# A change to a kernel

A Trainium2 kernel in raw Bass. Each change is traced through the code before it is run; then its result is given, and at the end why.

## The inputs

From the reference program:

~~~python
D_MODEL = 1024
BATCH = 1
SEQ = 512
DEPTH = 2
CHUNK = 64
Q_BLOCK = 128
N_A_LAYERS = DEPTH // 2
N_B_LAYERS = DEPTH - N_A_LAYERS
A_HEADS = 8
A_HEAD_DIM = D_MODEL // (2 * A_HEADS)
B_HEADS = 16
B_HEAD_DIM = D_MODEL // B_HEADS
LEFT_CHUNKS = 8
BAND_CHUNKS = LEFT_CHUNKS + 1
MAX_REL_DIST = 256
D_FF = -(-8 * D_MODEL // (3 * 256)) * 256
ROPE_THETA = 10000.0
LN_EPS = 1e-5
SUBLN_EPS = 1e-5
DEEPNORM_ALPHA = (2 * DEPTH) ** 0.25
DEEPNORM_BETA = (8 * DEPTH) ** -0.25
N_META = 16
EPS = 1e-6
HG_HEADS = 4
HG_DIM = 128
HG_WIDTH = HG_HEADS * HG_DIM
RET_HEADS = 4
RET_DK = 32
RET_DV = 64
RET_QK_WIDTH = RET_HEADS * RET_DK
RET_V_WIDTH = RET_HEADS * RET_DV
ROPE_BASE = 10000.0
LRU_WIDTH = 256
LRU_BLOCKS = 4
LRU_BLOCK = LRU_WIDTH // LRU_BLOCKS
LRU_CONV = 4
LRU_C = 8.0
D_MIX = HG_WIDTH + RET_V_WIDTH + LRU_WIDTH
IN_COLS = sum(IN_SIZES)
IN_SPLITS = tuple(int(s) for s in np.cumsum(IN_SIZES)[:-1])
D_FF_2 = 2816
FFN_CONV = 3
_drawn_inputs = setup_inputs
def setup_inputs(seed=0):
    out = dict(first_inputs(seed))
    for name, value in second_inputs(seed + 1).items():
        if name != "x":
            out[name + "_2"] = value
    return out
def setup_inputs(seed=0):
    import zlib
    import numpy as np
    out = dict(_drawn_inputs(seed))
    spreads = {}
    factors = {'a_subln_g': 4.776,
     'b_rel_bias': 4.545,
     'hg_lb_logits_2': 8.0,
     'hg_norm_g_2': 4.875,
     'ret_norm_g_2': 6.869,
     'lru_gate_a_b_2': 64.0,
     'lru_gate_i_b_2': 33.25,
     'norm_ffn_g_2': 2.955,
     'ffn_conv_b_2': 5.587,
     'final_norm_g_2': 8.014,
     'lru_conv_b_2': 5.985}
    for name, (base, spread) in spreads.items():
        noise = np.random.default_rng([zlib.crc32(name.encode()), seed]).standard_normal(out[name].shape)
        drawn = base * np.exp(spread * noise) if base else spread * noise
        out[name] = __import__('jax').numpy.asarray(drawn.astype(out[name].dtype))
    for name, factor in factors.items():
        out[name] = (out[name] * factor).astype(out[name].dtype)
    return out
~~~

## The kernel

This version passes the check below. Parts that the changes do not touch are left out, as marked.

~~~python
import math
from contextlib import ExitStack
import numpy as np
import concourse.bass as bass
from concourse import mybir
D = 1024
T = 528
META = 16
FF = 2816
NF = FF // 128
ALPHA = 4.0 ** 0.25
RAW = 2
NS = 3
# ... lines 14 to 26 left out
    u, at = 3, 0
    for i, (name, slots) in enumerate(MIXER_TILES):
# ... lines 29 to 31 left out
def unit_plan():
    plan, first = [], {}
# ... lines 34 to 39 left out
        first[stage] = len(plan)
# ... lines 41 to 64 left out
    first["bo"] = len(plan)
# ... lines 66 to 68 left out
    for l in range(2):
# ... lines 70 to 73 left out
        for name, _ in MIXER_TILES:
# ... lines 75 to 85 left out
    at, n = {}, 0
# ... lines 87 to 89 left out
        at[name] = n
# ... lines 91 to 94 left out
class Counts:
    def __init__(self):
        self.value, self.counted = {}, False
# ... lines 98 to 101 left out
class Line:
    def __init__(self, counts, sem):
        self.counts, self.sem = counts, sem
    def begin(self, engine):
        self.engine, self.n, self.passed = engine, 0, {}
    def wait_ge(self, sem, value):
        if self.passed.get(id(sem), 0) < value:
            self.engine.wait_ge(sem, value)
            self.passed[id(sem)] = value
    def up(self, *event):
        self.n += 1
        if self.counts.counted:
            assert self.counts.value[event] == (self.sem, self.n), event
        else:
            assert event not in self.counts.value, event
            self.counts.value[event] = (self.sem, self.n)
        return self.sem, 1
class Blank:
    def __getattr__(self, name):
        return self
    def __call__(self, *args, **named):
        return self
class Weave:
    def __init__(self, slots, *works):
        self.works = [[w, n / slots, 0.0] for w, n in works]
    def slot(self):
        for w in self.works:
            w[2] += w[1]
            while w[2] >= 0.999:
                w[2] -= 1.0
                next(w[0], None)
    def finish(self):
        left = [w[0] for w in self.works]
        while left:
            left = [w for w in left if next(w, self) is not self]
class Threads:
    def __init__(self, *works):
        self.works = [[w, n, s0, s1, 0] for w, n, s0, s1 in works]
        self.at = 0
    def slot(self):
        self.at += 1
        for w in self.works:
            due = (self.at - w[2]) * w[1] // (w[3] - w[2])
            while w[4] < min(due, w[1]):
                w[4] += 1
                next(w[0], None)
    def slots(self, n):
        for _ in range(n):
            self.slot()
    def finish(self):
        for w in self.works:
            for _ in w[0]:
                pass
def mixer_threads(hgrn, lru, ret_scores, ret_values, lru_gate, ret_gate):
    return Threads((hgrn(0), 14, 1, 52), (hgrn(1), 14, 54, 96), (hgrn(2), 14, 98, 136), (hgrn(3), 14, 138, 184),
                   (lru(), 8, 10, 60), (ret_scores(), 6, 78, 114), (ret_values(), 8, 157, 187), (lru_gate(), 3, 172, 184),
                   (ret_gate(), 3, 188, 206))
def one(b):
    return [(512 * b, META, T)]
# ... lines 161 to 168 stand in the diff
    return [(a, b) for a, b in ((c0, min(c1, 264)), (max(c0, 264), c1)) if a < b]
HV = [(META, 264), (264, T)]
def tokens(s):
    first = (META - 2 if s == 6 else META) if s >= 6 else 0
# ... lines 173 to 184 left out
def build(nc, wts, xT, mT, pp, cst, cstm, tA, tR, causal, biasT, gates, out, spill):
    F = mybir.dt.float32
    R = mybir.dt.float32r
# ... lines 188 to 191 left out
    plan, first = unit_plan()
# ... lines 193 to 195 left out
    with ctx:
# ... lines 197 to 216 left out
        AH = [sb(f"AH{i}", [128, 4, 512], R, ph) for i in range(2)]
        AL = [sb(f"AL{i}", [128, 4, 512], R, ph) for i in range(2)]
        VN = sb("VN", [128, 4, 512], F, ph)
        OH = sb("OH", [128, 8, 512], R, ph)
        OL = sb("OL", [128, 8, 512], R, ph)
        cosA = sb("cosA", [128, 2, 512], F, ph)
        qraw = [sb(f"qraw{i}", [128, 512], F, ph) for i in range(2)]
# ... lines 224 to 229 left out
        OH2 = sb("OH2", [128, 8, 512], R, ph)
        OL2 = sb("OL2", [128, 8, 512], R, ph)
# ... lines 232 to 278 left out
        at = Counts()
# ... lines 280 to 304 left out
        def rope_buffers(g, n):
            i = (4 * g + n) % 3
            if i == 2:
                return tmp[2][:, 0:512], tmp[3][:, 0:512], i
            return qraw[i][:, :], qswap[i][:, :], i
# ... lines 310 to 316 left out
        def sp_program(nc, e):
# ... lines 318 to 320 left out
            for c in range(NU // 2):
                while swaps and swaps[0][0] + NS <= 2 * (c - RAW) + 1:
                    _, g, n = swaps.pop(0)
                    q, r, i = rope_buffers(g, n)
                    sp.wait_ge(*at("qraw", g, n))
# ... lines 326 to 383 left out
        def pe_program(nc, e):
# ... lines 385 to 390 left out
            def give(banks, *events):
                for b in banks:
                    free[b] = events
# ... lines 394 to 405 left out
            def early(u, regions, ver):
                pe.wait_ge(*at("wlo", u))
                pe.wait_ge(*at("wlo", u + 1))
                pe.wait_ge(*at("wlo", u + 2))
                for k in range(8):
                    pe.wait_ge(*at("xl", ver, k))
                    for n in range(3):
                        ins = part(u + n, k, regions[n], XH, XL, k, 0, k == 0, k == 7)
                        if k == 7:
                            ins.then_inc(*pe.up("unit", u + n))
# ... lines 416 to 434 left out
            def early_one(u, ver, between):
                take(0, 1, 2)
                early_halves(u, lambda n, hf: in_bank(n, *HV[hf]), ver, True, between)
# ... lines 438 to 482 left out
            def values_of(layer, g, u, slot):
                pe.wait_ge(*at("wlo", u))
                pe.wait_ge(*at("wlo", u + 1))
                for b in range(2):
                    take(b)
                    for k in range(8):
# ... lines 489 to 497 left out
                        elif k == 7:
                            ins.then_inc(*pe.up(*(("unit", u + 1) if b else ("vhalf", layer, g))))
                        slot(k)
# ... lines 501 to 506 left out
            def pair_a(p):
                def scores(n):
# ... lines 509 to 512 left out
                    hi, lo = AH[p % 2], AL[p % 2]
                    for j, (q, k) in enumerate(((lo, hi), (hi, lo), (hi, hi))):
# ... lines 515 to 548 left out
                for lane in range(2):
                    b0 = 2 + 2 * lane
                    pe.wait_ge(*at("osq", p, lane))
                    take(b0)
                    nc.tensor.matmul(bank(b0), ones_head, tmp[lane][:, 0:512], start=True, stop=True).then_inc(*pe.up("ams", p, lane))
                    give((b0,), ("aln", p, lane))
# ... lines 555 to 575 stand in the diff
                    take(*{a // 512 for a, _, _ in r})
                    for i, k in enumerate(ks):
                        pe.wait_ge(*at(*xev, k))
                        part(u + n, k, r, xh, xl, k, c0, i == 0, False)
                        work.slot()
                work.finish()
            def layer_norm(s, tiles, us, xh, xl, c0):
                last = len(us)
                for m in range(8 - last):
# ... lines 585 to 587 left out
                    tiles(m, one(b))
# ... lines 589 to 609 left out
                def beside(m, kt):
                    if last == 2:
                        if m == 6 and kt == 3:
                            mean(0)
                        elif m == 7 and kt == 2:
                            var(0, *range(8))
                    elif kt == 3:
                        mean(0)
                    elif kt == 11:
# ... lines 619 to 639 left out
                def between(phase, k):
# ... lines 641 to 656 left out
            def out_and_norm(s, u, work, oh, ol, ev):
                out_first(u, work, oh, ol, range(6), [one(ln_bank(s, m)) for m in range(3)], (ev,), META)
                def tiles(m, r):
                    if m < 3:
                        finish_tile(u + m, r, oh, ol, (6, 7), (ev,), META)
                    else:
                        tile(u + m, r, oh, ol, c0=META)
                return layer_norm(s, tiles, ((u + 6,), (u + 7,)), oh, ol, META)
# ... lines 665 to 675 left out
            def feed_forward(l, between):
                U = first[f"f{l}"]
                early_one(U, 1 + 2 * l, between)
                for n in range(2 * NF):
                    b = n % 4
                    if n >= 3:
                        take(b)
                        tile(U + n, one(b), XH, XL)
# ... lines 684 to 687 left out
            def group_b(g):
                def scores(n):
                    i, lane = n // 2, n % 2
                    b0, ke = 2 + 2 * lane, 128 * (n // 2 + 1)
                    pe.wait_ge(*at("bl", g, 2 + lane))
                    take(b0, b0 + 1)
                    hi, lo = BH[g % 2], BL[g % 2]
                    for j, (q, k) in enumerate(((lo, hi), (hi, lo), (hi, hi))):
# ... lines 696 to 711 left out
                def values(lane):
# ... lines 713 to 722 left out
                    give((b,), ("ol2", 2 * g + lane))
# ... lines 724 to 730 left out
                        yield
                for lane in range(2):
                    values(lane)
# ... lines 734 to 754 stand in the diff
                    p = m % 3
                    take(2 * p, 2 * p + 1)
# ... lines 757 to 777 left out
                def between(phase, k):
                    if phase == 0 and k == 3:
                        sums(1)
                return between if s < 7 else sums(1)
# ... lines 782 to 954 left out
            def idle(n):
                for _ in range(n):
                    yield
            def mixer(l, between):
                U = first[f"m{l}"]
                ver = 4 + 2 * l
                early_two(U, ver, between)
                for n, name in enumerate(("hf", "hq", "hg")):
                    give((2 * n, 2 * n + 1), (name, l, 0))
                works = mixer_threads(lambda h: hgrn(l, h), lambda: lru(l), lambda: ret_scores(l), lambda: ret_values(l), lambda: idle(3),
                                      lambda: idle(3))
                def slot(k):
                    works.slot()
                for i, name, u, _, _ in mixer_units():
                    p = i % 2
                    if name in WIDE:
                        wide_tokens(U + u, p, (name, l), slot)
                    else:
                        take(2 * p, 2 * p + 1)
                        tile(U + u, two(p), XH, XL, slot)
                        give((2 * p, 2 * p + 1), (name[:2], l, int(name[2])))
                UO = first[f"mo{l}"]
                out_first(UO, works, GH, GL, (0, 1, 2, 6, 7, 3), [pair_of(0, ver), pair_of(1, ver)], ("gl", l), 0)
# ... lines 978 to 984 left out
            def conv_glu(l, between):
                U = first[f"g{l}"]
                early_two(U, 5 + 2 * l, between)
# ... lines 988 to 992 left out
                    give((2 * p, 2 * p + 1), ("conv", l, n))
                UD = first[f"g{l}d"]
# ... lines 995 to 1005 stand in the diff
                rest = conv_glu(l, rest)
        def act_program(nc, e):
            act.begin(e)
            done = [0]
            def highs(upto):
                while done[0] <= min(upto, NU - 1):
# ... lines 1012 to 1017 left out
                    nc.scalar.activation(WH[:, u % NS, 0:length(u)], raw[:, u // 2 % RAW, a:a + length(u)], ACT.Copy
                                         ).then_inc(*act.up("whi", u))
            def pair_a(p):
                for n in range(10):
                    i, lane = n // 2, n % 2
                    b0, ke = 2 + 2 * lane, 128 * (n // 2 + 1)
                    if n < 8:
# ... lines 1025 to 1028 left out
                        elif p:
# ... lines 1030 to 1035 left out
                    if n >= 2:
# ... lines 1037 to 1040 left out
                        nc.scalar.activation(turned(aTs[lane], i),
                                             bank(6, 128 * i + 128).rearrange("p (j c) -> p j c", c=128), ACT.Copy
                                             ).then_inc(*act.up("aT", p, n - 2))
                    yield
                for lane in range(2):
                    act.wait_ge(*at("apv", p, lane))
                    if p:
                        act.wait_ge(*at("ol", 2 * p - 2 + lane))
# ... lines 1049 to 1056 left out
                for lane in range(2):
                    act.wait_ge(*at("anorm", p, lane))
                    nc.scalar.activation(OH[:, 2 * p + lane, :], tmp[lane][:, 0:512], ACT.Copy).then_inc(*act.up("oh", 2 * p + lane))
                    yield
            def layer_a():
                U = first["a"]
# ... lines 1063 to 1082 stand in the diff
                        else:
                            act.wait_ge(*at("lam2"))
# ... lines 1085 to 1102 stand in the diff
                for u in units:
                    highs(u + NS)
                top = units[-1] + NS
# ... lines 1106 to 1126 left out
                if s == 3:
# ... lines 1128 to 1134 left out
                    for m in range(8):
# ... lines 1136 to 1139 left out
                        elif m == 3:
                            highs(top + 3)
                        elif m == 4:
# ... lines 1143 to 1149 left out
                for m in range(8):
# ... lines 1151 to 1153 left out
                    elif m == 3:
                        highs(top + 4 - last)
                    elif m >= 5:
# ... lines 1157 to 1177 left out
            def feed(s, m, hf):
                a, b = tokens(s)[hf]
                act.wait_ge(*at("rnm", s, m, hf))
                nc.scalar.activation(XH[:, m, a:b], tmp[m % 4][:, a:b], ACT.Copy).then_inc(*act.up("xh", s + 1, m, hf))
            def feed_forward(l):
                U = first[f"f{l}"]
                for n in range(2 * NF):
# ... lines 1185 to 1187 left out
                    elif n == 0:
# ... lines 1189 to 1195 left out
                    if n % 2:
                        act.wait_ge(*at("mul", l, m))
                        nc.scalar.activation(HH[:, m, :], tmp[m % 4][:, 0:512], ACT.Copy).then_inc(*act.up("hh", l, m))
# ... lines 1199 to 1206 left out
            def group_b(g):
                for n in range(10):
                    if n < 8:
                        i, lane = n // 2, n % 2
                        s = stats(lane, i)
                        act.wait_ge(*at("bmax", g, n))
                        for hf in range(2):
                            q = pr(lane, i, hf)[:, 0:128 * (i + 1)]
                            nc.scalar.activation(q, q, ACT.Exp, bias=s[:, hf:hf + 1], accum_out=s[:, 2 + hf:3 + hf]
                                                 ).then_inc(*act.up("bexp", g, n, hf))
                    yield
                    for hf in range(2):
                        if n >= 2:
                            i, lane = (n - 2) // 2, n % 2
                            act.wait_ge(*at("bt", g, n - 2, hf))
                            if g:
                                act.wait_ge(*at("bpv", g - 1, lane))
                            nc.scalar.activation(turned(aTB[lane][hf], i),
                                                 bank(bank_t(g, hf), 128 * i + 128).rearrange("p (j c) -> p j c", c=128), ACT.Copy
                                                 ).then_inc(*act.up("bT", g, n - 2, hf))
                        yield
                for lane in range(2):
                    act.wait_ge(*at("bpv", g, lane))
                    nc.scalar.activation(OH2[:, 2 * g + lane, :], bank(3 + 2 * lane), ACT.Copy).then_inc(*act.up("oh2", 2 * g + lane))
                    yield
# ... lines 1232 to 1243 stand in the diff
                        if g >= 2:
                            act.wait_ge(*at("bs", g - 2, 7))
# ... lines 1246 to 1267 stand in the diff
                for m, us in enumerate(units[:8 - last]):
                    for u in us:
                        highs(u + NS)
# ... lines 1271 to 1293 left out
                for m in range(8):
# ... lines 1295 to 1299 left out
                    elif m == 4:
# ... lines 1301 to 1304 left out
            def hgrn(l, h):
                for _ in range(7):
# ... lines 1307 to 1312 left out
                for r in range(0, 128, 32):
                    nc.scalar.activation(scd[r:r + 32, :, r:r + 32], SD[r:r + 32, 0:128].rearrange("p (j c) -> p j c", c=32), ACT.Copy
# ... lines 1315 to 1317 left out
                for i, (r0, r1, c) in enumerate(((0, 32, 32), (64, 96, 96), (0, 64, 64))):
                    nc.scalar.activation(scd[r0:r1, :, c:c + r1 - r0], pb[r0:r1, :, c:c + r1 - r0], ACT.Copy
# ... lines 1320 to 1324 left out
                nc.scalar.activation(KT[:, 0:384], P[:, 2560:2944], ACT.Copy).then_inc(*act.up("hkt0", l, h))
                nc.scalar.activation(KT[0:16, 384:512], P[0:16, 2944:3072], ACT.Copy).then_inc(*act.up("hkt", l, h))
# ... lines 1327 to 1332 left out
                nc.scalar.activation(QAs[0][:, :], pair_bank(3), ACT.Copy).then_inc(*act.up("ho", l, h))
# ... lines 1334 to 1341 left out
                nc.scalar.activation(GH[:, h, :], tmp[2], ACT.Copy).then_inc(*act.up("gh", l, h))
# ... lines 1343 to 1362 left out
            def lru_gate(l):
                for n in range(2):
                    act.wait_ge(*at("la7", l, n))
                    nc.scalar.activation(GH[:, 6 + n, :], hseq[n], ACT.Copy).then_inc(*act.up("gh", l, 6 + n))
                    yield
                yield
            def ret_scores(l):
# ... lines 1370 to 1372 left out
                nc.scalar.activation(KTr[:, 0:384], P[:, 2560:2944], ACT.Copy).then_inc(*act.up("rkt0", l))
                nc.scalar.activation(KTr[0:16, 384:512], P[0:16, 2944:3072], ACT.Copy).then_inc(*act.up("rkt", l))
                yield
            def ret_values(l):
                yield
                yield
                for n in range(2):
                    act.wait_ge(*at("rpv", l, n))
                    act.wait_ge(*at("ht", l, 3))
                    nc.scalar.activation(ro[n][:, :], pair_bank(3), ACT.Copy).then_inc(*act.up("ro", l, n))
# ... lines 1383 to 1396 left out
            def ret_gate(l):
                for n in range(2):
                    act.wait_ge(*at("rgm", l, n))
                    nc.scalar.activation(GH[:, 4 + n, :], ro[n][:, :], ACT.Copy).then_inc(*act.up("gh", l, 4 + n))
                    yield
                yield
            def mixer(l):
# ... lines 1404 to 1420 left out
                def lx(u, p, n):
# ... lines 1422 to 1424 left out
                    nc.scalar.activation(LX[n][:, 3:T + 3], pair_bank(p), ACT.Copy).then_inc(*act.up("lx", l, n))
                def raw_head(name):
                    def evict(u, p, n):
                        act.wait_ge(*at("unit", u))
                        act.wait_ge(*at("lconv", l, n))
                        nc.scalar.activation(rraw[n], pair_bank(p), ACT.Copy).then_inc(*act.up(name, l, n))
# ... lines 1431 to 1439 left out
                def wide(name, u, p, slots):
                    dst, c = {"v0": (VI, 0), "v1": (VI, 256), "rv": (VR, 0)}[name]
                    for j, (b, n) in enumerate(((2 * p, 1), (2 * (1 - p), 0), (2 * p + 1, 3))):
                        works.slots(4 if j == 1 else 8)
                        act.wait_ge(*(at("unit", u + 1) if j == 2 else at(name, l, "part", j)))
                        if j == 1:
                            act.wait_ge(*at("vr0", l))
                            nc.scalar.activation(dst[0:META, 0, c:c + 256], P[0:META, 512 * b:512 * b + 256], ACT.Copy
                                                 ).then_inc(*act.up(name, l, j))
                        else:
                            nc.scalar.activation(dst[:, n:n + 2, c:c + 256], bank(b).rearrange("p (n c) -> p n c", c=256), ACT.Copy
                                                 ).then_inc(*act.up(name, l, j))
                evicts = {"hf": hf, "hq": hq, "hg": hg, "lx": lx, "rq": raw_head("rq"), "rk": raw_head("rk"), "rg": rg, "ly": ly}
                for n, evict in enumerate((hf, hq, hg)):
                    highs(U + n + NS)
                    evict(U + n, n, 0)
                works = mixer_threads(lambda h: hgrn(l, h), lambda: lru(l), lambda: ret_scores(l), lambda: ret_values(l), lambda: lru_gate(l),
                                      lambda: ret_gate(l))
                for i, name, u, _, slots in mixer_units():
                    if name in WIDE:
                        wide(name, U + u, i % 2, slots)
                        highs(U + u + 1 + NS)
                    else:
                        works.slots(slots)
                        evicts[name[:2]](U + u, i % 2, int(name[2]))
                        highs(U + u + NS)
                works.slots(12)
                works.finish()
                UO = first[f"mo{l}"]
                residual(4 + 2 * l, [(UO + m,) for m in range(8)], 2)
            def conv_glu(l):
                U = first[f"g{l}"]
                a0, a1 = tokens(4 + 2 * l)[0][0], tokens(5 + 2 * l)[0][0]
                for n in range(2 * NF):
# ... lines 1474 to 1488 left out
                    else:
                        act.wait_ge(*at("gmul", l, m))
                        nc.scalar.activation(GHH[:, m, a1:], tmp[2 * m % 4][:, a1:], ACT.Copy).then_inc(*act.up("ghh", l, m))
# ... lines 1492 to 1496 left out
            for k in range(8):
                act.wait_ge(x_loaded[k], 16)
                nc.scalar.activation(XH[:, k, C1], X[:, k, C1], ACT.Copy).then_inc(*act.up("xh", 0, k))
                if k in (1, 3):
                    highs((k + 1) // 2)
# ... lines 1502 to 1512 stand in the diff
                mixer(l)
                conv_glu(l)
# ... lines 1515 to 1517 left out
        def dve_program(nc, e):
            dve.begin(e)
            done = [0]
            def lows(upto):
                while done[0] <= min(upto, NU - 1):
                    u = done[0]
                    done[0] += 1
                    a = length(u - 1) if u % 2 else 0
                    dve.wait_ge(*at("whi", u))
                    nc.vector.tensor_tensor(WL[:, u % NS, 0:length(u)], raw[:, u // 2 % RAW, a:a + length(u)],
                                            WH[:, u % NS, 0:length(u)].bitcast(F), ALU.subtract).then_inc(*dve.up("wlo", u))
            def lam():
                lv = par("lam", 0, 256)
                dve.wait_ge(p_loaded, 16)
                nc.vector.tensor_tensor(qraw[0][:, 0:64], lv[:, 0:64], lv[:, 64:128], ALU.mult).then_inc(*dve.up("lam0"))
                nc.vector.tensor_tensor(qraw[0][:, 64:128], lv[:, 128:192], lv[:, 192:256], ALU.mult).then_inc(*dve.up("lam1"))
                dve.wait_ge(*at("lam1"))
                nc.vector.tensor_reduce(small[:, 0:2], qraw[0][:, 0:128].rearrange("p (a b) -> p a b", a=2), AX.X, ALU.add
# ... lines 1536 to 1541 left out
            def pair_a(p):
                def largest(n):
                    i, lane = n // 2, n % 2
                    b0, ke = 2 + 2 * lane, 128 * (n // 2 + 1)
                    both = P[:, 512 * b0:512 * b0 + 1024].rearrange("p (m c) -> p m c", m=2)[:, :, 0:ke]
                    dve.wait_ge(*at("as", p, n))
                    nc.vector.tensor_reduce(stats(lane, i)[:, 0:2], both, AX.X, ALU.max, negate=True).then_inc(*dve.up("amax", p, n))
                def difference(n):
                    i, lane = n // 2, n % 2
                    ke, s = 128 * (n // 2 + 1), stats(n % 2, n // 2)
                    q = pr(lane, i, 0)[:, 0:ke]
                    dve.wait_ge(*at("aexp", p, n))
                    nc.vector.reciprocal(s[:, 4:6], s[:, 2:4]).then_inc(*dve.up("ar", p, n))
                    dve.wait_ge(*at("ar", p, n))
                    nc.vector.tensor_tensor(s[:, 3:4], s[:, 5:6], small[:, 2:3], ALU.mult).then_inc(*dve.up("ar1", p, n))
                    nc.vector.tensor_scalar(q, q, s[:, 4:5], None, ALU.mult).then_inc(*dve.up("asc", p, n))
                    dve.wait_ge(*at("asc", p, n))
                    nc.vector.scalar_tensor_tensor(q, pr(lane, i, 1)[:, 0:ke], s[:, 3:4], q, ALU.mult, ALU.add).then_inc(*dve.up("adiff", p, n))
                for n in range(10):
                    if n < 8:
                        largest(n)
                    yield
                    if 1 <= n < 9:
                        difference(n - 1)
                    yield
                yield
                yield
                for lane in range(2):
                    dve.wait_ge(*at("ars", p, lane))
                    nc.vector.scalar_tensor_tensor(tmp[lane][:, 0:512], bank(3 + 2 * lane), small[:, 3:4], tmp[lane][:, 0:512],
                                                   ALU.mult, ALU.mult).then_inc(*dve.up("anorm", p, lane))
                    yield
                for lane in range(2):
                    h = 2 * p + lane
                    dve.wait_ge(*at("oh", h))
                    nc.vector.tensor_tensor(OL[:, h, :], tmp[lane][:, 0:512], OH[:, h, :].bitcast(F), ALU.subtract
                                            ).then_inc(*dve.up("ol", h))
                    yield
            def layer_a():
                U = first["a"]
                def rotate(g, n):
                    q, r, i = rope_buffers(g, n)
                    dve.wait_ge(*at("qraw", g, n))
                    dve.wait_ge(swapped[i], 64 * ((4 * g + n) // 3 + 1))
                    nc.vector.tensor_tensor(q, q, cosA[:, 0, :], ALU.mult).then_inc(*dve.up("ropec", g, n))
                    nc.vector.tensor_tensor(r, r, cosA[:, 1, :], ALU.mult).then_inc(*dve.up("ropes", g, n))
                    dve.wait_ge(*at("ropes", g, n))
                    nc.vector.tensor_tensor(q, q, r, ALU.add).then_inc(*dve.up("rope", g, n))
                def low_part(g, n):
# ... lines 1591 to 1610 stand in the diff
                        lows(u + NS)
                    dve.wait_ge(*at("unit", us[-1]))
# ... lines 1613 to 1626 left out
                    lows(us[-1] + NS)
# ... lines 1628 to 1746 left out
            def decays(l):
# ... lines 1748 to 1780 left out
                for i, n in enumerate((13, 11, 9, 7, 5, 3, 1)):
# ... lines 1782 to 1792 left out
            def group_b(g):
                def biased(n):
                    i, lane = n // 2, n % 2
                    ke, s, b0 = 128 * (i + 1), stats(lane, i), 2 + 2 * lane
                    k = 4 * lane + 2 * (i % 2)
                    both = X[:, k:k + 2, META:META + ke]
                    dve.wait_ge(*at("bs", g, n))
                    for hf in range(2):
                        dve.wait_ge(bias_loaded[2 * lane + hf], 16 * (g + 1))
                        if n >= 4:
                            dve.wait_ge(*at("bt", g, n - 4, hf))
                        elif g:
                            dve.wait_ge(*at("bt", g - 1, n + 4, hf))
                    nc.vector.tensor_tensor(both, P[:, 512 * b0:512 * b0 + 1024].rearrange("p (h c) -> p h c", h=2)[:, :, 0:ke],
                                            TM[:, 2 * lane:2 * lane + 2, 512 - ke:512], ALU.add).then_inc(*dve.up("badd", g, n))
                    dve.wait_ge(*at("badd", g, n))
                    nc.vector.tensor_reduce(s[:, 0:2], both, AX.X, ALU.max, negate=True).then_inc(*dve.up("bmax", g, n))
                def normal(n):
                    i, lane = n // 2, n % 2
                    s = stats(lane, i)
                    dve.wait_ge(*at("bexp", g, n, 1))
                    nc.vector.reciprocal(s[:, 4:6], s[:, 2:4]).then_inc(*dve.up("br", g, n))
                    dve.wait_ge(*at("br", g, n))
                    for hf in range(2):
                        q = pr(lane, i, hf)[:, 0:128 * (i + 1)]
                        nc.vector.tensor_scalar(q, q, s[:, 4 + hf:5 + hf], None, ALU.mult
                                                ).then_inc(*dve.up(*(("bnorm", g, n) if hf else ("bnorm0", g, n))))
                for n in range(10):
                    if n < 8:
                        biased(n)
                    yield
                    if 1 <= n < 9:
                        normal(n - 1)
                    yield
                    yield
                yield
                for lane in range(2):
                    t = 2 * g + lane
                    dve.wait_ge(*at("oh2", t))
                    nc.vector.tensor_tensor(OL2[:, t, :], bank(3 + 2 * lane), OH2[:, t, :].bitcast(F), ALU.subtract
                                            ).then_inc(*dve.up("ol2", t))
                    yield
            def layer_b():
                U = first["b"]
                def low_part(g, n):
                    dve.wait_ge(*at("bh", g, n))
# ... lines 1839 to 1870 stand in the diff
                    for u in us[:-1]:
                        lows(u + NS)
# ... lines 1873 to 1879 left out
                    lows(us[-1] + NS)
# ... lines 1881 to 1888 left out
                def beside():
                    if last == 1:
                        lows(top + 2)
# ... lines 1892 to 1896 left out
                lows(top + 1)
                rms_half(s, g0, 0, beside)
                lows(top + 4 - last)
                rms_half(s, g0, 1)
            def hgrn(l, h):
                lbv = lbvs[l]
                Q, K, A, B = Qs[h % 2], hK, hA, hB
                def prep(lev):
# ... lines 1905 to 1923 left out
                    elif lev:
# ... lines 1925 to 2100 left out
            def mixer(l):
                U = first[f"m{l}"]
                lows(U + 2 + NS)
                works = mixer_threads(lambda h: hgrn(l, h), lambda: lru(l), lambda: ret_scores(l), lambda: ret_values(l), lambda: lru_gate(l),
                                      lambda: ret_gate(l))
                due = U + 2
                for i, name, u, _, slots in mixer_units():
                    works.slots(2)
                    lows(due + NS)
                    works.slots(slots - 2)
                    due = U + u + 1 if name in WIDE else U + u
                works.slots(2)
                lows(due + NS)
                works.slots(10)
                works.finish()
                UO = first[f"mo{l}"]
                residual(4 + 2 * l, [(UO + m,) for m in range(8)], 2, pc["nffn"] + 8 * l)
            def conv_glu(l):
                U = first[f"g{l}"]
                a0, a1 = tokens(4 + 2 * l)[0][0], tokens(5 + 2 * l)[0][0]
                for n in range(2 * NF):
# ... lines 2122 to 2127 left out
                    if n == 0:
                        lows(U + NS)
# ... lines 2130 to 2138 left out
                    lows(U + n + NS)
# ... lines 2140 to 2144 left out
            lows(0)
            for k in range(8):
                dve.wait_ge(x_loaded[k], 16)
                dve.wait_ge(*at("xh", 0, k))
                nc.vector.tensor_tensor(XL[:, k, C1], X[:, k, C1], XH[:, k, C1].bitcast(F), ALU.subtract).then_inc(*dve.up("xl", 0, k))
                if k in (1, 3):
# ... lines 2151 to 2161 stand in the diff
                mixer(l)
                conv_glu(l)
        programs = (pe_program, act_program, dve_program, pool_program, sp_program)
# ... lines 2165 to 2167 left out
        at.counted = True
        block = ctx.enter_context(nc.Block())
        @block.sync
        def _(e):
            sp_program(nc, e)
        @block.gpsimd
        def _(e):
            pool_program(nc, e)
        @block.scalar
        def _(e):
            act_program(nc, e)
        @block.vector
        def _(e):
            dve_program(nc, e)
        @block.tensor
        def _(e):
# ... lines 2184 to 2219 left out
def pack_weights(w):
    plan, _ = unit_plan()
# ... lines 2222 to 2230 left out
    at, n = param_columns()
# ... lines 2232 to 2289 left out
~~~

## The check

Each version is built for the chip and then run in the instruction-level simulator with its race detector on. The run must end, and the outputs must be finite and agree with the reference within bounds. A version can fail by a data race, a semaphore race, a deadlock, NaN or inf, wrong values, a read of memory that it has not written, or a refusal by the build. The simulator fills memory that was never written with NaN and refuses most reads of bytes that still belong to an earlier tile.

## Change 1, to the kernel above

~~~diff
--- before.py
+++ after.py
@@ -161,8 +161,13 @@
 def two(p):
     a = 1024 * p + 248
     return [(a, 0, 264), (a + 264, 264, T)]
-def rope_slots(g):
-    return (15, 23, 31, 39) if g else (30, 32, 34, 39)
+def rope_slots(q):
+    for g in range(4):
+        for n, at in enumerate((-17, -9, -1, 7) if g else (-2, 0, 2, 7)):
+            if 48 * g + at == q:
+                yield g, n
+def attention_steps(g):
+    return 34 if g == 3 else 48
 def ln_bank(s, m):
     return (0, 1, 2 if s else 7)[m % 3]
 def segments(c0, c1):
@@ -555,21 +560,22 @@
                     yield
             def layer_a():
                 U = first["a"]
+                early(U, [one(0), one(1), one(2)], 0)
+                for n in range(3):
+                    give((n,), ("qraw", 0, n))
+                work = Threads()
+                def slot(k):
+                    work.slot()
                 for g in range(4):
-                    work = Weave(48, (pair_a(g - 1), 26)) if g else Weave(48)
-                    def slot(k):
-                        work.slot()
-                    if g == 0:
-                        early(U, [one(0), one(1), one(2)], 0)
-                        for n in range(3):
-                            give((n,), ("qraw", 0, n))
-                    for n in range(3 if g == 0 else 0, 4):
+                    for n in range(0 if g else 3, 4):
                         b = bank_a(g, n)
                         take(b)
                         tile(U + 6 * g + n, one(b), XH, XL, slot)
                         give((b,), ("qraw", g, n))
+                    work.finish()
+                    work = Threads((pair_a(g), 26, 10, attention_steps(g)))
                     values_of(0, g, U + 6 * g + 4, slot)
-                    work.finish()
+                return work
             def out_first(u, work, xh, xl, ks, regions, xev, c0):
                 for n, r in enumerate(regions):
                     pe.wait_ge(*at("wlo", u + n))
@@ -734,21 +740,22 @@
                     yield
             def layer_b(between):
                 U = first["b"]
+                early_one(U, 2, between)
+                for n in range(3):
+                    give((n,), ("bl", 0, n))
+                work = Threads()
+                def slot(k):
+                    work.slot()
                 for g in range(4):
-                    work = Weave(48, (group_b(g - 1), 33)) if g else Weave(48)
-                    def slot(k):
-                        work.slot()
-                    if g == 0:
-                        early_one(U, 2, between)
-                        for n in range(3):
-                            give((n,), ("bl", 0, n))
-                    for n in range(3 if g == 0 else 0, 4):
+                    for n in range(0 if g else 3, 4):
                         b = bank_a(g, n)
                         take(b)
                         tile(U + 6 * g + n, one(b), XH, XL, slot)
                         give((b,), ("bl", g, n))
+                    work.finish()
+                    work = Threads((group_b(g), 33, 3, attention_steps(g)))
                     values_of(1, g, U + 6 * g + 4, slot)
-                    work.finish()
+                return work
             def residual(s, tiles, us, xh, xl):
                 last = len(us)
                 for m in range(8 - last):
@@ -995,11 +1002,11 @@
                 return residual(5 + 2 * l, lambda m, r: down(UD, m, r, GHH, GHL, "ghl", l, 0), (range(UD + 21, UD + 24),), GHH, GHL)
             pe.wait_ge(c_loaded, 16)
             pe.wait_ge(*at("mask3"))
-            layer_a()
-            rest = out_and_norm(0, first["ao"], Weave(18, (pair_a(3), 26)), OH, OL, "ol")
+            work = layer_a()
+            rest = out_and_norm(0, first["ao"], work, OH, OL, "ol")
             rest = feed_forward(0, rest)
-            layer_b(rest)
-            rest = out_and_norm(2, first["bo"], Weave(18, (group_b(3), 33)), OH2, OL2, "ol2")
+            work = layer_b(rest)
+            rest = out_and_norm(2, first["bo"], work, OH2, OL2, "ol2")
             rest = feed_forward(1, rest)
             for l in range(2):
                 rest = mixer(l, rest)
@@ -1063,20 +1070,19 @@
                 nc.scalar.preload_act_table_set("natural_log_exp_and_others")
                 act.wait_ge(*at("lam2"))
                 nc.scalar.activation(small[:, 0:2], small[:, 0:2], ACT.Exp).then_inc(*act.up("lam3"))
-                def high_part(g, k):
-                    for n, at_k in enumerate(rope_slots(g)):
-                        if k == at_k + 1:
-                            act.wait_ge(*at("rope", g, n))
-                            if g >= 2:
-                                act.wait_ge(*at("as", g - 2, 7))
-                            nc.scalar.activation(AH[g % 2][:, n, :], rope_buffers(g, n)[0], ACT.Copy).then_inc(*act.up("ah", g, n))
+                def high_parts(q):
+                    for g, n in rope_slots(q - 1):
+                        act.wait_ge(*at("rope", g, n))
+                        if g >= 2:
+                            act.wait_ge(*at("as", g - 2, 7))
+                        nc.scalar.activation(AH[g % 2][:, n, :], rope_buffers(g, n)[0], ACT.Copy).then_inc(*act.up("ah", g, n))
+                work = Threads()
                 for g in range(4):
-                    work = Weave(48, (pair_a(g - 1), 26)) if g else Weave(48)
                     for n in range(4):
                         if g or n == 3:
                             for k in range(8):
                                 work.slot()
-                                high_part(g, 8 * n + k)
+                                high_parts(48 * g - 32 + 8 * n + k)
                         act.wait_ge(*at("unit", U + 6 * g + n))
                         if 4 * g + n >= 3:
                             act.wait_ge(*at("al", *divmod(4 * g + n - 3, 4)))
@@ -1085,18 +1091,23 @@
                         nc.scalar.activation(rope_buffers(g, n)[0], bank(bank_a(g, n)), ACT.Copy, scale=0.125 if n < 2 else 1.0
                                              ).then_inc(*act.up("qraw", g, n))
                         highs(U + 6 * g + n + NS)
+                    work.finish()
+                    work = Threads((pair_a(g), 26, 10, attention_steps(g)))
                     if g >= 2:
                         act.wait_ge(*at("apv", g - 2, 1))
                     vc = 256 * (g % 2)
                     for b in range(2):
                         for k in range(8):
                             work.slot()
-                            high_part(g, 32 + 8 * b + k)
+                            high_parts(48 * g + 8 * b + k)
                         act.wait_ge(*(at("unit", U + 6 * g + 5) if b else at("vhalf", 0, g)))
                         for n in (2 * b, 2 * b + 1):
                             nc.scalar.activation(VN[:, n, vc:vc + 256], v_psum(n), ACT.Copy).then_inc(*act.up("v", 0, g, n))
                     highs(U + 6 * g + 5 + NS)
-                    work.finish()
+                works_on(work)
+            def works_on(work):
+                work.slots(18)
+                work.finish()
             def layer_norm(s, ver, units, last):
                 l, j = s // 2, s % 2
                 nc.scalar.preload_act_table_set("natural_log_exp_and_others")
@@ -1232,12 +1243,11 @@
             def layer_b():
                 U = first["b"]
                 nc.scalar.preload_act_table_set("natural_log_exp_and_others")
+                work = Threads()
                 for g in range(4):
-                    work = Weave(48, (group_b(g - 1), 33)) if g else Weave(48)
                     for n in range(4):
                         if g or n == 3:
-                            for _ in range(8):
-                                work.slot()
+                            work.slots(8)
                         if g == 0 and n == 0:
                             highs(U + NS)
                         act.wait_ge(*at("unit", U + 6 * g + n))
@@ -1246,22 +1256,18 @@
                         nc.scalar.activation(BH[g % 2][:, n, :], bank(bank_a(g, n)), ACT.Copy, scale=0.125 if n < 2 else 1.0
                                              ).then_inc(*act.up("bh", g, n))
                         highs(U + 6 * g + n + NS)
+                    work.finish()
+                    work = Threads((group_b(g), 33, 3, attention_steps(g)))
                     if g >= 2:
                         act.wait_ge(*at("bpv", g - 2, 1))
                     vc = 256 * (g % 2)
                     for b in range(2):
-                        for _ in range(8):
-                            work.slot()
+                        work.slots(8)
                         act.wait_ge(*(at("unit", U + 6 * g + 5) if b else at("vhalf", 1, g)))
                         for n in (2 * b, 2 * b + 1):
                             nc.scalar.activation(VB[:, n, vc:vc + 256], v_psum(n), ACT.Copy).then_inc(*act.up("v", 1, g, n))
                     highs(U + 6 * g + 5 + NS)
-                    work.finish()
-            def tail(slots, work):
-                w = Weave(slots, work)
-                for _ in range(slots):
-                    w.slot()
-                w.finish()
+                works_on(work)
             def residual(s, units, last):
                 a0 = tokens(s)[0][0]
                 nc.scalar.preload_act_table_set("natural_log_exp_and_others")
@@ -1502,11 +1508,9 @@
             act.wait_ge(c_loaded, 16)
             act.wait_ge(p_loaded, 16)
             layer_a()
-            tail(18, (pair_a(3), 26))
             layer_norm(0, 1, range(first["ao"], first["ao"] + 6), 2)
             feed_forward(0)
             layer_b()
-            tail(18, (group_b(3), 33))
             layer_norm(2, 3, range(first["bo"], first["bo"] + 6), 2)
             feed_forward(1)
             for l in range(2):
@@ -1591,20 +1595,26 @@
                     dve.wait_ge(*at("ah", g, n))
                     nc.vector.tensor_tensor(AL[g % 2][:, n, :], rope_buffers(g, n)[0], AH[g % 2][:, n, :].bitcast(F), ALU.subtract
                                             ).then_inc(*dve.up("al", g, n))
+                def turns(q):
+                    for g, n in rope_slots(q):
+                        rotate(g, n)
+                    for g, n in rope_slots(q - 3):
+                        low_part(g, n)
                 dve.wait_ge(cos_loaded, 16)
+                for k in range(8):
+                    if k == 2:
+                        lows(U + 2 + NS)
+                    turns(k - 8)
                 for g in range(4):
-                    work = Weave(48, (pair_a(g - 1), 26)) if g else Weave(48)
-                    for k in range(0 if g else 24, 48):
+                    work = Threads((pair_a(g), 26, 10, attention_steps(g)))
+                    for k in range(attention_steps(g)):
                         work.slot()
-                        if k % 8 == 2 and k < 40:
-                            lows(U + 6 * g + k // 8 - 1 + NS)
-                        for n, at_k in enumerate(rope_slots(g)):
-                            if k == at_k:
-                                rotate(g, n)
-                            elif k == at_k + 3:
-                                low_part(g, n)
+                        if k == 2:
+                            lows(U + 6 * g + 3 + NS)
+                        elif k % 8 == 2 and k > 10:
+                            lows(U + 6 * g + 3 + k // 8 + NS)
+                        turns(48 * g + k)
                     work.finish()
-                lows(U + 23 + NS)
             def layer_norm(s, ver, tiles, last):
                 for m, us in enumerate(tiles[:8 - last]):
                     for u in us[:-1]:
@@ -1839,32 +1849,26 @@
                     nc.vector.scalar_tensor_tensor(BL[g % 2][:, n, :], bank(bank_a(g, n)), 0.125 if n < 2 else 1.0,
                                                    BH[g % 2][:, n, :].bitcast(F), ALU.mult, ALU.subtract
                                                    ).then_inc(*dve.up("bl", g, n))
+                lows(U + NS)
+                for n in range(3):
+                    low_part(0, n)
+                lows(U + 2 + NS)
                 for g in range(4):
-                    work = Weave(48, (group_b(g - 1), 33)) if g else Weave(48)
-                    if g == 0:
-                        lows(U + NS)
-                        for n in range(3):
-                            low_part(0, n)
-                    for n in range(4 if g else 1):
-                        for k in range(8):
-                            work.slot()
-                            if k == 1 and n:
-                                low_part(g, n - 1)
-                            if k == 2:
-                                lows(U + 6 * g + (n if g else 3) - 1 + NS)
-                    for k in range(16):
+                    work = Threads((group_b(g), 33, 3, attention_steps(g)))
+                    for k in range(attention_steps(g)):
                         work.slot()
                         if k == 1:
                             low_part(g, 3)
-                        if k == 2:
+                        elif k == 4:
                             lows(U + 6 * g + 3 + NS)
+                        elif g == 3 and k == 18:
+                            lows(U + 23 + NS)
+                        elif g < 3 and k > 16:
+                            if k % 8 == 1 and k > 17:
+                                low_part(g + 1, k // 8 - 3)
+                            elif k % 8 == 2:
+                                lows(U + 6 * g + 3 + k // 8 + NS)
                     work.finish()
-                lows(U + 23 + NS)
-            def tail(slots, work):
-                w = Weave(slots, work)
-                for _ in range(slots):
-                    w.slot()
-                w.finish()
             def residual(s, tiles, last, g0):
                 a0 = tokens(s)[0][0]
                 for m, us in enumerate(tiles[:8 - last]):
@@ -2151,11 +2155,9 @@
                     lows((k + 1) // 2)
             lam()
             layer_a()
-            tail(18, (pair_a(3), 26))
             layer_norm(0, 1, [(first["ao"] + m,) for m in range(8)], 2)
             feed_forward(0)
             layer_b()
-            tail(18, (group_b(3), 33))
             layer_norm(2, 3, [(first["bo"] + m,) for m in range(8)], 2)
             feed_forward(1)
             for l in range(2):
~~~

### Trace

1. Hunks in order.
 - `rope_slots(q)` now yields `(g, n)` from one running slot number. `attention_steps(g)` is 48, or 34 for g = 3.
 - PE `layer_a`: `Threads((pair_a(g), 26, 10, attention_steps(g)))` is made before `values_of(0, g, ...)` and finished after group g+1's tiles. The last one is returned.
 - PE `layer_b`: the same with `group_b(g)`, 33 pieces starting at slot 3.
 - PE main: the returned work goes into `out_and_norm`.
 - ACT `layer_a`: `high_parts(q)`, new Threads, and `works_on` (18 slots, then finish).
 - ACT `layer_b`: the same threads. `tail` is removed, and so are its calls.
 - DVE `layer_a`: a prelude of 8 `turns`, then `attention_steps(g)` slots per group with new `lows` places.
 - DVE `layer_b`: the same, with `low_part` and `lows` replaced. `tail` and its calls are removed.
 - No buffer, bank or shape changes. Semaphore counts move only in order.

2. Do the rope places stay the same? The old group position k had the values phase beginning at 32, so q = 48g + k - 32.
 - Old places 15, 23, 31, 39 become -17, -9, -1, 7. Old 30, 32, 34, 39 become -2, 0, 2, 7. These match.
 - DVE's prelude covers q = -8..-1. The groups cover 0..47, 48..95, 96..143 and 144..177.
 - The last rotate is 144+7 = 151 and its low part comes at 154, inside 177.
 - ACT passes `48 * g - 32 + 8 * n + k`, which is -8..-1 for g = 0, n = 3 and 16..47 for g = 1, then `48 * g + 8 * b + k`, which is 0..15. Every q up to 159 is visited once, and `high_parts` uses q-1, so the last high part falls at 152. All 16 parts are issued on both engines.

3. Do the thread lengths agree across the engines?
 - PE has 16 slots in `values_of` and 32 in the next four tiles, 48 in all. For g = 3 it has 16 and then whatever `out_first` gives before `work.finish()`.
 - ACT has 16 + 32, and for g = 3 it has 16 + `work.slots(18)` = 34. DVE has `range(attention_steps(g))`.
 - At slot 48, due is 38*26//38 = 26; at slot 34 of g = 3 it is 24*26//24 = 26. The pieces line up.

4. Does a first attention piece start before its operands exist?
 - For g < 3 the first piece of `pair_a` is due at slot 12 (2*26//38 = 1). For g = 3 it is due at slot 11 (1*26//24 = 1).
 - DVE's `low_part(g, 3)` comes at k = 10, just after slot 11's piece. That piece on DVE is `largest(0)`, waiting on `("as", p, 0)`, a lane 0 score.
 - By k = 10, parts 0, 1 and 2 have all been issued: their lows are at 48g-14, -6 and +2 for g ≥ 1, and at 1, 3 and 5 for g = 0.
 - PE's own wait inside `scores` of `pair_a` is in left-out lines. The layer B twin waits on `("bl", g, 2 + lane)`, which for lane 0 is part 2. Nothing printed makes this block.

5. Layer B's DVE order.
 - `low_part(g, 3)` at k = 1 precedes the first `group_b` piece: slot 5 for g < 3 (2*33//45 = 1), slot 4 for g = 3 (33//31 = 1).
 - `low_part(g + 1, k // 8 - 3)` falls at k = 25, 33, 41, giving parts 0, 1, 2. k = 17 is excluded by `k > 17`.
 - `lows` run at k = 4 to U+6g+3+NS, then at 18, 26, 34, 42 to U+6g+5+NS up to U+6g+8+NS. The last equals U+6(g+1)+2+NS, what `values_of` of the next group needs (units +4 and +5, with NS = 3).
 - For g = 3 the branch `elif g < 3 and k > 16` is shut and `g == 3 and k == 18` gives U+23+NS. The end is guarded explicitly.

6. Layer A's `lows`, worked the same way.
 - Prelude: U+2+NS = U+5, enough for units up to 5 of group 0.
 - At k = 2: U+6g+3+NS. Then `elif k % 8 == 2 and k > 10: lows(U + 6 * g + 3 + k // 8 + NS)`.
 - For g = 0, k = 18, 26, 34, 42 give U+5, U+6, U+7, U+8, each plus NS. These follow ACT's `highs(U + 6 * g + n + NS)` in group 1 and are right.
 - For g = 3, k runs to 33. k = 2 gives U+21+NS = U+24. k = 18 gives U+18+3+2+NS = U+26. k = 26 also meets the condition: U+18+3+3+NS = U+27. Unlike layer B, nothing here limits g to below 3.

7. Who provides `whi` for unit U+27 when DVE reaches k = 26? `lows` includes its bound (`while done[0] <= min(upto, NU - 1)`) and does `dve.wait_ge(*at("whi", u))`.
 - On ACT the greatest bound in `layer_a` is `highs(U + 6 * g + 5 + NS)` at g = 3, which is U+26. Then comes `works_on(work)`: 18 slots and `finish`.
 - The next printed `highs` are in `layer_norm`: `for u in units: highs(u + NS)`, the first with bound `first["ao"]` + 3, after `works_on` has ended. So `("whi", U+27)` is queued behind all of `pair_a(3)` on ACT.
 - U+27 is not capped by `NU - 1`: the feed-forward, layer B and mixer units all follow.

8. Can ACT finish `pair_a(3)` while DVE stands at k = 26? DVE's slot is 27, where due = (27-10)*26//24 = 18 pieces.
 - DVE's generator gives 20 pieces in its `for n in range(10)` loop, two bare yields, then the `anorm` pieces, resumed at calls 23 and 24. Neither `("anorm", 3, 0)` nor `("anorm", 3, 1)` has been issued after 18 calls.
 - ACT's generator contains `act.wait_ge(*at("anorm", p, lane))` before writing `OH`. With p = 3 that wait must pass before `work.finish()` returns.
 - So ACT waits for `anorm` from DVE, while DVE waits for `whi` of U+27 from ACT. Each queue is in order: the Trainium skill states that ScalarE and VectorE are strict FIFO, so neither reaches its later increment.

9. Could another engine break the ring? `anorm` is raised only by `dve.up("anorm", p, lane)` and `whi` only by `act.up("whi", u)`. PE supplies neither. `Line.wait_ge` drops a wait only if a value at least as large on that semaphore was already waited for on that engine; a pass on the later `whi` count cannot precede the increment itself. The ring stands.

10. Could the old order have had this? It ended `layer_a` with `lows(U + 23 + NS)`, U+26, and its k < 40 bound gave at most U+21+NS at g = 3. DVE's first request beyond U+26 lay after its `tail(18, (pair_a(3), 26))`. The extra call is new.

11. Remaining places. The removed `tail` calls are matched by `works_on` on ACT and the 34-slot loops on DVE. `VN` and `VB` still carry their `apv` and `bpv` waits on group g-2. The definitions of `bank_a` and `bank_t` are left out, so bank sharing under the new overlap stays open.

12. Weighing. The ring of steps 7 and 8 closes on every schedule, in layer A's last group and early in the run. The open bank question is only possible. The forecast is a deadlock between ACT and DVE at g = 3, k = 26.

Verdict before the run: it deadlocks (chance of passing: 3 in 100).

### Result

The version deadlocked.

~~~text
DeadlockException: Deadlock detected!
simulate(): machine quiescent with 56 timeline(s) still parked — deadlock:
  core 0 I-1227: parked on SemWait { wait: SyncWait { sync_type: semaphore, id: 102, ant_name: Some("dve_done"), wait_mode: sem_ge_imm, wait_value: Some(279), wait_reg: None }, receive_overhead_ns: 8 }
  core 0 I-175: parked on SemWait { wait: SyncWait { sync_type: semaphore, id: 102, ant_name: Some("dve_done"), wait_mode: sem_ge_imm, wait_value: Some(278), wait_reg: None }, receive_overhead_ns: 0 }
  core 0 I-4253: parked on SemWait { wait: SyncWait { sync_type: semaphore, id: 101, ant_name: Some("act_done"), wait_mode: sem_ge_imm, wait_value: Some(213), wait_reg: None }, receive_overhead_ns: 7 }
[cut]
~~~

## Trying a fix

Step 7 holds, with step 8. In `layer_a`, g = 3, k = 26 asks for U+27. That fits the message: a wait on `act_done` 213, likely `whi` of U+27, beside `dve_done` 278 and 279, likely `wlo` of U+27 and `anorm`. The last group must stop at U+23+NS.

~~~diff
--- before.py
+++ after.py
@@ -1612,5 +1612,5 @@
                         if k == 2:
                             lows(U + 6 * g + 3 + NS)
-                        elif k % 8 == 2 and k > 10:
+                        elif k % 8 == 2 and k > 10 and (g < 3 or k == 18):
                             lows(U + 6 * g + 3 + k // 8 + NS)
                         turns(48 * g + k)
~~~

For g = 3 the calls now end at k = 18 with U+23+NS, which ACT's `highs` reaches before `works_on`, so DVE goes on to `anorm`. U+27 is left to `layer_norm`, as before the change, and groups 0 to 2 keep their calls. No buffer changes. Layer B already has this guard. The remaining risk is a second fault that the deadlock hid, in the earlier attention starts or in layer B's left-out waits on `X` and the banks. Chance of passing: 82 in 100.

The patched version passed the check.

The run confirms that with U+23+NS as the last bound for g = 3 both engines get through; the patched version was not run on a chip. The patch cures the fault and gives up nothing: U+27 is asked for later, in `layer_norm`, and every early attention start stays. No other printed place needs mending. The match of 213, 278 and 279 to events rests on left-out lines.

## Why change 1 failed

The deciding rule comes from the code: `lows(upto)` waits for each unit with `dve.wait_ge(*at("whi", u))`, and only ACT raises `whi`, in its own program order. ACT in turn cannot finish `pair_a(3)` without `anorm` from DVE. A request that DVE makes in the last group before it issues both `anorm` events may therefore not pass what ACT issues before it waits for them.

Before the change `lows(U + 23 + NS)` was the last request ahead of `tail(18, (pair_a(3), 26))`.

A chip would hang too (not run): the Trainium skill gives ScalarE and VectorE strict FIFO queues.

The trace in hindsight. The cause was reached in steps 6 to 8, and their numbers that decide it hold on a recount.

One false statement, in step 6: "These follow ACT's `highs(U + 6 * g + n + NS)` in group 1". Of the four bounds at g = 0, the first, U+5+NS, comes from group 0's `highs(U + 6 * g + 5 + NS)`; the other three come from group 1. The ring is unaffected.

Step 4 left PE's own wait in `pair_a` to left-out lines, and step 11 left bank sharing open. The patched version keeps the same overlap and passed, so the check finds no fault there.

To carry over. When a loop asks in each trip for what the next trip needs, evaluate each prefetch bound in the last trip too, whatever that trip's length, and check that the engine supplying it issues it before any work that waits on the requester's later pieces.
